# A change to a kernel

A Trainium2 kernel in raw Bass. Each change is traced through the code before it is run; then its result is given, and at the end why.

## The inputs

From the reference program:

~~~python
D_MODEL = 1024
BATCH = 1
SEQ = 2048
DEPTH = 2
DEC_BATCH = 8
DEC_SEQ = 1
PAST_LEN = 2048
PAGE_SIZE = 128
N_A = DEPTH // 2
N_B = DEPTH - N_A
N_HEADS = 16
HEAD_DIM = 64
N_KV = 2
GROUP = N_HEADS // N_KV
D_MAIN = N_HEADS * HEAD_DIM
D_RNN = D_MAIN
N_BLOCKS = 16
BLOCK_W = D_RNN // N_BLOCKS
CONV_W = 4
LRU_C = 8.0
WINDOW = 128
ROPE_THETA = 10000.0
N_MEM = 256
MEM_HEADS = 4
MEM_HD = 128
D_MEMW = MEM_HEADS * MEM_HD
D_IN = 2 * D_MAIN + 2 * D_MEMW
D_CAT = D_MAIN + D_MEMW
EPS = 1e-6
NEG = -1e30
kernel_name = "hawk_yoco_swa_sink_memxattn_step"
_drawn_inputs = setup_inputs
def setup_inputs(seed: int = 0) -> dict:
    key = jax.random.key(seed)
    ks = jax.random.split(key, 25)
    nrm = jax.random.normal
    a0 = jax.random.uniform(ks[20], (N_A, D_RNN), minval=0.9, maxval=0.999)
    return {
        'x_prompt': nrm(ks[0], (BATCH, SEQ, D_MODEL), jnp.float32),
        'x_sample': nrm(ks[1], (DEC_BATCH, DEC_SEQ, D_MODEL), jnp.float32),
        'cache_mem_k': nrm(ks[2], (DEPTH, DEC_BATCH, N_MEM, MEM_HEADS, MEM_HD), jnp.float32),
        'cache_mem_v': nrm(ks[3], (DEPTH, DEC_BATCH, N_MEM, MEM_HEADS, MEM_HD), jnp.float32),
        'state_lru_h': 0.5 * nrm(ks[4], (N_A, DEC_BATCH, D_RNN), jnp.float32),
        'state_conv': nrm(ks[5], (N_A, DEC_BATCH, CONV_W - 1, D_RNN), jnp.float32),
        'cache_win_k': nrm(ks[6], (DEC_BATCH, WINDOW, N_KV, HEAD_DIM), jnp.float32),
        'cache_win_v': nrm(ks[7], (DEC_BATCH, WINDOW, N_KV, HEAD_DIM), jnp.float32),
        'mem_prompt': nrm(ks[8], (BATCH, N_MEM, D_MODEL), jnp.float32),
        'norm_g': 1.0 + 0.05 * nrm(ks[9], (DEPTH, D_MODEL), jnp.float32),
        'w_in': nrm(ks[10], (DEPTH, D_MODEL, D_IN), jnp.float32) * D_MODEL ** -0.5,
        'w_out': nrm(ks[11], (DEPTH, D_CAT, D_MODEL), jnp.float32) * D_CAT ** -0.5,
        'mem_norm_g': 1.0 + 0.05 * nrm(ks[12], (DEPTH, D_MODEL), jnp.float32),
        'w_mem_kv': nrm(ks[13], (DEPTH, D_MODEL, 2 * D_MEMW), jnp.float32) * D_MODEL ** -0.5,
        'conv_w': nrm(ks[14], (N_A, CONV_W, D_RNN), jnp.float32) * CONV_W ** -0.5,
        'conv_b': 0.02 * nrm(ks[15], (N_A, D_RNN), jnp.float32),
        'lru_wa': nrm(ks[16], (N_A, N_BLOCKS, BLOCK_W, BLOCK_W), jnp.float32) * BLOCK_W ** -0.5,
        'lru_ba': 0.1 * nrm(ks[17], (N_A, D_RNN), jnp.float32),
        'lru_wx': nrm(ks[18], (N_A, N_BLOCKS, BLOCK_W, BLOCK_W), jnp.float32) * BLOCK_W ** -0.5,
        'lru_bx': 0.1 * nrm(ks[19], (N_A, D_RNN), jnp.float32),
        'lru_lambda': jnp.log(a0) - jnp.log1p(-a0),
        'kv_norm_g': 1.0 + 0.05 * nrm(ks[21], (D_MODEL,), jnp.float32),
        'w_kv': nrm(ks[22], (D_MODEL, 2 * N_KV * HEAD_DIM), jnp.float32) * D_MODEL ** -0.5,
        'sinks': 0.5 * nrm(ks[23], (N_B, N_HEADS), jnp.float32),
        'final_g': 1.0 + 0.05 * nrm(ks[24], (D_MODEL,), jnp.float32),
    }
def setup_inputs(seed=0):
    import zlib
    import numpy as np
    out = dict(_drawn_inputs(seed))
    spreads = {}
    factors = {}
    for name, (base, spread) in spreads.items():
        noise = np.random.default_rng([zlib.crc32(name.encode()), seed]).standard_normal(out[name].shape)
        drawn = base * np.exp(spread * noise) if base else spread * noise
        out[name] = __import__('jax').numpy.asarray(drawn.astype(out[name].dtype))
    for name, factor in factors.items():
        out[name] = (out[name] * factor).astype(out[name].dtype)
    return out
~~~

## The kernel

This version passes the check below. Parts that the changes do not touch are left out, as marked.

~~~python
import numpy as np
import concourse.bass as bass
from concourse import mybir
from contextlib import ExitStack
F32 = mybir.dt.float32
F32R = mybir.dt.float32r
ALU = mybir.AluOpType
ACT = mybir.ActivationFunctionType
AX_X = mybir.AxisListType.X
D = 1024
KT = D // 128
T = 2048
# ... lines 13 to 16 left out
NCH = T // CH
# ... lines 18 to 21 left out
NMH = 4
# ... lines 23 to 40 left out
class Mem:
    def __init__(self, nc, ctx):
# ... lines 43 to 96 left out
        self.kmt_d = nc.dram_tensor("kmt_scratch", (128, NMH * M), F32).ap()
# ... lines 98 to 106 left out
def start(nc, m, sem, A, outs):
# ... lines 108 to 128 left out
    kmt, vm = m.at("kmt0", [128, NMH, M], V0 + 40992), m.at("vm0", [128, 2, DMEM], V0 + 45088)
# ... lines 130 to 425 left out
def items(nc, m, sem, l, A, st, prior=None):
    P = f"it{l}_"
    names = ("w_hi w_lo b_done g_done b_free g_free kv_ld s_done m_ready e_done p_ready t_done pta_ready "
             "ptv_ready o_done z_ready gz_free n_done n_free zeros").split()
    names += ("ach uc_ready ri_done q2_ready sq_ready a_ready" if l == 0 else
              "cs_ld q_ready d_ready es_done x_cur kc_ld k_ready v_tr v_ready wk_t wk_r wk_out").split()
    B = {n: 0 for n in names}
    if l == 0:
        S = {n: sem(P + n) for n in names}
        loaded, row_stored = ([sem(f"{P}{n}{p}") for p in range(2)] for n in ("w_loaded", "row_stored"))
        stored = [sem(f"{P}stored{p}") for p in range(4)]
    else:
        S = {n: prior["S"][n] if n in prior["S"] else st[n] if n in st else sem(P + n) for n in names}
        loaded, row_stored, stored = prior["loaded"], prior["row_stored"], prior["stored"]
        B.update({n: NCH * NI for n in ("b_done", "g_done", "b_free", "g_free", "z_ready", "gz_free")},
                 **{n: NI for n in ("n_done", "n_free")}, w_hi=KT * NI, w_lo=KT * NI,
                 **{n: NCH * NMH for n in ("s_done", "m_ready", "p_ready", "t_done", "pta_ready", "ptv_ready", "o_done")},
                 e_done=4 * NCH * NMH, zeros=1, **st["ended"])
# ... lines 444 to 446 left out
    after = lambda n, count: (S[n], B[n] + count)
# ... lines 448 to 462 left out
    else:
# ... lines 464 to 466 left out
        kmt, vm = buf("kmt", [128, NMH, M], 41984), buf("vm", [128, 2, DMEM], 46080)
# ... lines 468 to 474 left out
    row_bank = {"kv": S3, "mem": S3, "main": S3 if l == 0 else T1}
    NP = (NI - NMH) // 2
    NW = NI + l
    first = {"kv": 0, "mem": l, "main": l + NMH}
    G = NMH * NCH
    def item(kind, i, p):
        return 2 * i + p + first[kind]
    def proj(kind, i, p, c):
        return NCH * item(kind, i, p) + c
    def chunk(kind, i, p, c):
        return NCH * (item(kind, i, p) - l) + c
    def before(i, p, c, n=1):
# ... lines 487 to 498 left out
    halves = (range(0, KT // 2), range(KT // 2, KT))
    def weights_act(act, w, ks=range(KT)):
        act.wait_ge(loaded[w % 2], loaded_0 + 16 * (w // 2 + 1))
        for k in ks:
            nc.scalar.activation(m.w_hi[w % 2][:, k, :], m.w_raw[w % 2][:, k, :], ACT.Copy,
                                 scale=m.prm[:, k, gain(w):gain(w) + 1]).then_inc(S["w_hi"], 1)
    def weights_low(v, w, ks=range(KT)):
        if w and 0 in ks:
            v.wait_ge(S["n_done"], B["n_done"] + w + 1)
        for k in ks:
            v.wait_ge(S["w_hi"], B["w_hi"] + KT * w + k + 1)
            nc.vector.scalar_tensor_tensor(m.w_lo[w % 2][:, k, :], m.w_raw[w % 2][:, k, :], m.prm[:, k, gain(w):gain(w) + 1],
                                           m.w_hi[w % 2][:, k, :].bitcast(F32), ALU.mult, ALU.subtract).then_inc(S["w_lo"], 1)
    def project(pe, kind, i, p, b, c, ready=None):
        ps, w = (PB, PG)[b], item(kind, i, p)
# ... lines 514 to 524 left out
    def project_samples(pe, kind, w):
        ps = row_bank[kind][:, 0:256]
        pe.wait_ge(S["n_free"], B["n_free"] + w + 1)
# ... lines 528 to 539 left out
    def evac_samples(act, kind, w):
# ... lines 541 to 544 left out
        nc.scalar.activation(row[w % 2][0:n, :], row_bank[kind][0:n, 0:256], ACT.Copy).then_inc(S["n_free"], 1)
    def store_samples(s, kind, w):
        n = 2 * NS if w == 0 else 128
        s.wait_ge(S["n_free"], B["n_free"] + w + 2)
        s.dma_start(m.srow_d[0:n, 256 * w:256 * w + 256], row[w % 2][0:n, :]).then_inc(row_stored[w % 2], 16)
    def of_samples(do, eng, kind, i, p):
        w = item(kind, i, p)
# ... lines 552 to 572 left out
    def store_z(s, kind, i, p, c):
        g = chunk(kind, i, p, c)
        s.wait_ge(S["z_ready"], B["z_ready"] + g + 1)
        s.dma_start(m.z_d[item(kind, i, p) - l, :, c * CH:(c + 1) * CH], gz[g % NG][:, :]).then_inc(stored[g % NG], 16)
# ... lines 577 to 640 left out
    def mem_act(act, between=None):
        for q, (i, p, c) in enumerate(MEM):
# ... lines 643 to 652 left out
            if c in (1, 2):
                weights_act(act, item("mem", i, p) + 1, halves[c - 1])
# ... lines 655 to 663 left out
    def mem_dve(v, chn):
        for q, (i, p, c) in enumerate(MEM):
# ... lines 666 to 671 left out
            if c in (2, 3):
                weights_low(v, item("mem", i, p) + 1, halves[c - 2])
    def mem_sp(s):
        for q, (i, p, c) in enumerate(MEM):
            if c == 0:
                w = item("mem", i, p)
# ... lines 678 to 698 left out
    def lru_pe(pe):
        for q in range(NL + 1):
            if q < NL:
                project(pe, "main", *LRU[q][:2], 0, q % 4)
# ... lines 703 to 706 left out
            if q < NL:
                project(pe, "main", *LRU[q][:2], 1, q % 4)
            if q == 0:
                mem_values(pe, *MEM[-1])
            if q < NL and q % 4 == 1:
                of_samples(project_samples, pe, "main", *LRU[q][:2])
# ... lines 713 to 727 left out
    def lru_act(act, ahead):
        chn = Chain(act, S["ach"])
        for q in range(NL + 2):
# ... lines 731 to 735 left out
            if q % 4 in (1, 2) and q < NL - 4:
                weights_act(act, item("main", *LRU[q][:2]) + 1, halves[q % 4 - 1])
            if q < NL:
                c = q % 4
                evac_branch(act, "main", *LRU[q], u_sb[:, 3 + c * CH:3 + (c + 1) * CH])
            if 1 <= q <= NL:
                lru_tanh(act, chn, q - 1)
            if q < NL:
                ahead["tiles_act"](act, q)
                evac_gate(act, "main", *LRU[q])
            ahead["weights_act"](act, q)
# ... lines 747 to 750 left out
            if q < NL and q % 4 == 1:
                of_samples(evac_samples, act, "main", *LRU[q][:2])
    def lru_conv(v, chn, q):
# ... lines 754 to 757 left out
        v.wait_ge(S["b_free"], B["b_free"] + proj("main", i, p, c) + 2)
# ... lines 759 to 770 left out
    def lru_scan(v, chn, q):
# ... lines 772 to 776 left out
        gate_result(v, "main", i, p, c, hh[c % 2][:, :])
        if c == NCH - 1:
            nc.vector.tensor_copy(m.out_t[:, 2 * i + p, 0:1], hh[c % 2][:, CH - 1:CH])
    def lru_dve(v, chn, ahead):
        for q in range(NL + 2):
# ... lines 782 to 786 left out
            if 1 <= q <= NL:
                gate_product(v, "main", *LRU[q - 1])
# ... lines 789 to 794 left out
            if q % 4 in (2, 3) and q < NL - 4:
                weights_low(v, item("main", *LRU[q][:2]) + 1, halves[q % 4 - 2])
# ... lines 797 to 802 left out
    def lru_sp(s, ahead):
        for q in range(NL + 2):
# ... lines 805 to 807 left out
            if q < NL and q % 4 == 0:
                i, p, c = LRU[q]
                w = item("main", i, p)
# ... lines 811 to 813 left out
                if q == 0:
                    s.wait_ge(S["p_ready"], B["p_ready"] + G)
                    load_bd(s, 0, 0)
                if (i, p) != (NP - 1, 1):
                    if q >= 4:
                        s.wait_ge(S["ri_done"], B["ri_done"] + q)
                    load_bd(s, i + p, 1 - p)
            if q == 0:
                store_z(s, "mem", *MEM[-2])
                store_z(s, "mem", *MEM[-1])
            if q >= 2:
                store_z(s, "main", *LRU[q - 2])
            if q < NL and q % 4 == 1:
                of_samples(store_samples, s, "main", *LRU[q][:2])
    def kv_flip(pe, c):
        pe.wait_ge(S["g_free"], B["g_free"] + c + 2)
        if c:
            pe.wait_ge(S["v_ready"], B["v_ready"] + c)
        for t in range(4):
            last = nc.tensor.transpose(T0[:, t * 128:(t + 1) * 128], vT[:, t * 128:(t + 1) * 128], m.ident[:, :])
        last.then_inc(S["v_tr"], 1)
    def kv_pe(pe, ready, free):
        for c in range(NCH):
            project(pe, "kv", 0, 0, 0, c, ready)
            free(pe, c)
            project(pe, "kv", 0, 0, 1, c)
            if c:
                kv_flip(pe, c - 1)
            if c == 1:
                of_samples(project_samples, pe, "kv", 0, 0)
    def kv_end_pe(pe):
        kv_flip(pe, NCH - 1)
        pe.wait_ge(S["k_ready"], B["k_ready"] + NCH)
        nc.tensor.transpose(T1[:, 0:128], kT[:, TT * 128:(TT + 1) * 128], m.ident[:, :]).then_inc(S["wk_t"], 1)
    def kv_act(act, behind):
        for c in range(NCH):
            if c:
                act.wait_ge(S["k_ready"], B["k_ready"] + c)
            evac_branch(act, "kv", 0, 0, c, kraw[:, :])
            act.wait_ge(S["g_done"], B["g_done"] + c + 1)
            if c:
                act.wait_ge(S["v_tr"], B["v_tr"] + c)
            nc.scalar.activation(vT[:, :], PG, ACT.Copy).then_inc(S["g_free"], 1)
            behind(act, c)
            if c:
                kv_values(act, c - 1)
            if c in (1, 2):
                weights_act(act, 1, halves[c - 1])
            if c == 1:
                of_samples(evac_samples, act, "kv", 0, 0)
    def kv_values(act, c):
        act.wait_ge(S["v_tr"], B["v_tr"] + c + 1)
        nc.scalar.activation(kV[:, 4 * c + 1:4 * c + 5, :], T0.rearrange("p (t e) -> p t e", t=4), ACT.Copy).then_inc(S["v_ready"], 1)
    def kv_end_act(act):
        kv_values(act, NCH - 1)
        act.wait_ge(S["wk_t"], B["wk_t"] + 1)
        nc.scalar.activation(wk[:, :], T1[:, 0:128], ACT.Copy).then_inc(S["wk_r"], 1)
    def kv_dve(v, chn):
        for c in range(NCH):
            v.wait_ge(S["b_free"], B["b_free"] + c + 2)
            chn.link(nc.vector.stream_shuffle(krot[:, :], kraw[:, :], PAIRS))
            v.wait_ge(S["kc_ld"], B["kc_ld"] + 16 * (c + 1))
            nc.vector.tensor_tensor(kraw[:, :], kraw[:, :], kcs[:, 0, :], ALU.mult)
            chn.link(nc.vector.tensor_tensor(krot[:, :], krot[:, :], kcs[:, 1, :], ALU.mult))
            nc.vector.tensor_tensor(kT[:, 128 + c * CH:128 + (c + 1) * CH], kraw[:, :], krot[:, :], ALU.add).then_inc(S["k_ready"], 1)
            if c in (2, 3):
                weights_low(v, 1, halves[c - 2])
    def kv_sp(s, outs):
        for c in range(NCH):
            if c:
                s.wait_ge(S["k_ready"], B["k_ready"] + c)
            s.dma_start(kcs[:, :, :], A["rope"][:, :, c * CH:(c + 1) * CH]).then_inc(S["kc_ld"], 16)
            if c == 1:
                of_samples(store_samples, s, "kv", 0, 0)
        s.wait_ge(S["wk_r"], B["wk_r"] + 1)
        s.dma_start(outs["wk_p"][0].rearrange("w g d -> w (g d)"), wk[:, :]).then_inc(S["wk_out"], 16)
        s.dma_start(outs["wv_p"][0].rearrange("w g d -> w (g d)"), kV[:, TT, :]).then_inc(S["wk_out"], 16)
    NQ = NCH * 2 * NP
    ipc = lambda q: (q // 8, q // 4 % 2, q % 4)
    def swa_flip(pe, q):
# ... lines 894 to 901 stand in the diff
        last.then_inc(S["t_done"], 1)
    def swa_scores(pe, q):
        c = q % NCH
        pe.wait_ge(S["q_ready"], B["q_ready"] + q + 1)
        if q:
            pe.wait_ge(S["m_ready"], B["m_ready"] + G + q)
        else:
            pe.wait_ge(S["z_ready"], B["z_ready"] + G)
            pe.wait_ge(S["n_free"], B["n_free"] + NMH + 3)
            pe.wait_ge(S["zeros"], B["zeros"] + 2)
            pe.wait_ge(S["k_ready"], B["k_ready"] + NCH)
            pe.wait_ge(S["v_ready"], B["v_ready"] + NCH)
        for t in range(4):
            for h in range(2):
                last = nc.tensor.matmul(m.bank[2 + 2 * h + t // 2][:, (t % 2) * 256:(t % 2 + 1) * 256],
                                        qf[q % 2][64 * h:64 * h + 64, t * 128:(t + 1) * 128],
                                        kT[64 * h:64 * h + 64, (4 * c + t) * 128:(4 * c + t + 2) * 128], start=True, stop=True)
        last.then_inc(S["s_done"], 1)
    def swa_values(pe, q):
        c = q % NCH
        pe.wait_ge(S["ptv_ready"], B["ptv_ready"] + G + q + 1)
        for t in range(4):
            for kt in range(2):
                for h in range(2):
                    last = nc.tensor.matmul(T0[64 * h:64 * h + 64, t * 128:(t + 1) * 128], kV[:, 4 * c + t + kt, 64 * h:64 * h + 64],
                                            PTs[:, h, kt, t * 128:(t + 1) * 128], start=(kt == 0), stop=(kt == 1))
        last.then_inc(S["o_done"], 1)
    def swa_pe(pe, tail):
        for q in range(NQ + 2):
            if q < NQ:
                project(pe, "main", *ipc(q)[:2], 0, q % 4)
            if q == 0:
                mem_flip(pe, *MEM[-1])
            if q >= 2:
                swa_flip(pe, q - 2)
            if 1 <= q <= NQ:
                swa_scores(pe, q - 1)
            if q < NQ:
                project(pe, "main", *ipc(q)[:2], 1, q % 4)
            else:
                tail(pe, q - NQ)
            if q == 0:
# ... lines 944 to 950 stand in the diff
        if q:
            act.wait_ge(S["t_done"], B["t_done"] + G + q)
        nc.scalar.activation(X[:, :, :], s_cur, ACT.Copy).then_inc(S["x_cur"], 1)
    def swa_exp(act, q):
        act.wait_ge(S["m_ready"], B["m_ready"] + G + q + 1)
        for j in range(8):
            e = nc.scalar.activation(X[:, j, :], X[:, j, :], ACT.Exp, bias=negm[:, j:j + 1], accum_out=rs[:, j:j + 1])
        e.then_inc(S["e_done"], 1)
        act.wait_ge(S["d_ready"], B["d_ready"] + q + 1)
        nc.scalar.activation(es, es, ACT.Exp).then_inc(S["es_done"], 1)
    def swa_act(act, ahead):
        for q in range(NQ + 2):
            if q == 0:
                mem_exp(act, *MEM[-1])
            if q < NQ:
                if q >= 1:
                    act.wait_ge(S["q_ready"], B["q_ready"] + q)
                evac_branch(act, "main", *ipc(q), qraw[:, :], SWA_SCALE)
            if 1 <= q <= NQ:
                swa_current(act, q - 1)
                ahead["weights_act"](act, q)
                swa_exp(act, q - 1)
            ahead["tiles_act"](act, q)
            if q < NQ:
                evac_gate(act, "main", *ipc(q))
# ... lines 976 to 984 stand in the diff
        if q:
            v.wait_ge(S["o_done"], B["o_done"] + G + q)
        for h in range(2):
            for a in range(2):
                r = nc.vector.tensor_tensor(PTs[:, h, a, :].rearrange("p (t k) -> p t k", t=4),
                                            (T0, T1)[h].rearrange("p (t k) -> p t k", t=4),
                                            m.tmask[:, a, :].unsqueeze(1).broadcast_to([128, 4, 128]), ALU.mult)
        r.then_inc(S["ptv_ready"], 1)
    def swa_rope(v, chn, q):
        x, y = qraw[:, :], qf[q % 2][:, :]
        v.wait_ge(S["b_free"], B["b_free"] + proj("main", *ipc(q)) + 2)
        if q >= 2:
            v.wait_ge(S["s_done"], B["s_done"] + G + q - 1)
        chn.link(nc.vector.stream_shuffle(y, x, PAIRS))
        v.wait_ge(S["cs_ld"], B["cs_ld"] + 16 * (q + 1))
        nc.vector.tensor_tensor(x, x, cs[:, 0, :], ALU.mult)
        chn.link(nc.vector.tensor_tensor(y, y, cs[:, 1, :], ALU.mult))
        nc.vector.tensor_tensor(y, x, y, ALU.add).then_inc(S["q_ready"], 1)
    def swa_max(v, chn, q):
        p, c = q // 4 % 2, q % NCH
        if c == 0:
            nc.vector.tensor_copy(sk[p][:, 0:1], m.sink_bc[:, q // 4:q // 4 + 1])
            chn.link(nc.vector.tensor_copy(sk[p][:, 1:2], m.sink_bc[:, 8 + q // 4:9 + q // 4]))
            chn.link(nc.vector.tensor_scalar(nsk[p], sk[p], -1.0, None, ALU.mult))
        v.wait_ge(S["x_cur"], B["x_cur"] + q + 1)
        pick = m.pick[:, :].bitcast(mybir.dt.int32)
        if c == 0:
            halves = X[:, :, :].rearrange("p (h t) k -> p h t k", h=2)
            prev = s_prev.rearrange("p (h t) k -> p h t k", h=2)
            for h in range(2):
                nc.vector.copy_predicated(halves[:, h, 0, :], pick, m.neg.broadcast_to([128, 128]))
                r = nc.vector.copy_predicated(halves[:, h, 1:4, :], pick.unsqueeze(1).broadcast_to([128, 3, 128]), prev[:, h, 1:4, :])
        else:
            r = nc.vector.copy_predicated(X[:, :, :], pick.unsqueeze(1).broadcast_to([128, 8, 128]), s_prev)
        chn.link(r)
        chn.link(nc.vector.tensor_reduce(mx[:, :], X[:, :, :], AX_X, ALU.max, negate=True))
        nc.vector.tensor_tensor(negm.rearrange("p (h t) -> p h t", h=2), mx.rearrange("p (h t) -> p h t", h=2), bc(nsk[p], 4), ALU.min).then_inc(S["m_ready"], 1)
        v.wait_ge(S["m_ready"], B["m_ready"] + G + q + 1)
        nc.vector.tensor_tensor(es.rearrange("p (h t) -> p h t", h=2), negm.rearrange("p (h t) -> p h t", h=2),
                                bc(sk[p], 4), ALU.add).then_inc(S["d_ready"], 1)
    def swa_norm(v, chn, q):
        v.wait_ge(S["e_done"], B["e_done"] + NCH * NMH * 4 + q + 1)
        v.wait_ge(S["es_done"], B["es_done"] + q + 1)
        chn.link(nc.vector.tensor_tensor(sden, rs[:, :], es[:, :], ALU.add))
        chn.link(nc.vector.reciprocal(rinv[:, :], sden))
        nc.vector.tensor_tensor(X[:, :, :], X[:, :, :], bc(rinv, 128), ALU.mult).then_inc(S["p_ready"], 1)
    def swa_result(v, q):
        v.wait_ge(S["o_done"], B["o_done"] + G + q + 1)
        gate_result(v, "main", *ipc(q), T0)
    def swa_dve(v, chn, ahead):
        for q in range(NQ + 2):
            if q == 0:
                mem_head(v, chn, G - 1)
            if q >= 2:
                swa_weights(v, q - 2)
            if q < NQ:
                swa_rope(v, chn, q)
            if 1 <= q <= NQ:
                swa_max(v, chn, q - 1)
            if q == 0:
                mem_result(v, *MEM[-1])
            if q >= 2:
                swa_result(v, q - 2)
            if 1 <= q <= NQ:
                swa_norm(v, chn, q - 1)
# ... lines 1050 to 1057 stand in the diff
                s.wait_ge(S["q_ready"], B["q_ready"] + q)
            else:
                s.wait_ge(S["s_done"], B["s_done"] + G)
                s.wait_ge(S["m_ready"], B["m_ready"] + G)
            s.dma_start(cs[:, :, :], A["rope"][:, :, q % 4 * CH:(q % 4 + 1) * CH]).then_inc(S["cs_ld"], 16)
        for q in range(NQ + 2):
            ahead["weights_sp"](s, q)
            if q < NQ and q % 4 == 0 and q < NQ - 4:
                w = item("main", *ipc(q)[:2])
                s.wait_ge(S["g_done"], B["g_done"] + NCH * w)
                load_w(s, w + 1)
            if q == 0:
                table(0)
                store_z(s, "mem", *MEM[-2])
                store_z(s, "mem", *MEM[-1])
            if q + 1 < NQ:
                table(q + 1)
            ahead["tiles_sp"](s, q)
# ... lines 1076 to 1082 stand in the diff
            act.sem_inc(S[n], 1)
    def free_gate(v):
        v.sem_inc(S["gz_free"], 1)
    def z_all_stored(eng):
        for p in range(NG):
            eng.wait_ge(stored[p], stored_0[p] + 16 * (NCH * NI // NG))
    def rows_all_stored(s):
        for p in range(2):
            s.wait_ge(row_stored[p], row_stored_0 + 16 * ((NW + 1 - p) // 2))
    return dict(S=S, after=after, z_all_stored=z_all_stored, rows_all_stored=rows_all_stored, G=G, NG=NG, NQ=NQ, NW=NW, PB=PB, PG=PG, loaded=loaded, stored=stored, row_stored=row_stored, load_w=load_w, z_stored=z_stored,
                weights_low=weights_low, weights_act=weights_act, free_banks=free_banks, free_gate=free_gate,
                mem_pe=mem_pe, mem_act=mem_act, mem_dve=mem_dve, mem_sp=mem_sp,
                lru_pe=lru_pe, lru_act=lru_act, lru_dve=lru_dve, lru_sp=lru_sp,
                swa_pe=swa_pe, swa_act=swa_act, swa_dve=swa_dve, swa_sp=swa_sp,
                kv_pe=kv_pe, kv_end_pe=kv_end_pe, kv_act=kv_act, kv_end_act=kv_end_act, kv_dve=kv_dve, kv_sp=kv_sp,
                kmt=kmt, vm=vm, zeroed=u_sb if l == 0 else (kT, kV))
def samples(nc, m, sem, l, A, outs, it, prior=None):
    P = f"sm{l}_"
    names = "rows_ld rows_tr rows_ev k_ld v_ld qd_zero qd_r sc_d mx_r ex_d pr_r pt_d pt_e pv_d pv_e ov_d zs_r".split()
    signals = {n: sem(P + n) for n in names} if l == 0 else prior["signals"]
    rows_ld, rows_tr, rows_ev, k_ld, v_ld, qd_zero, qd_r, sc_d, mx_r, ex_d, pr_r, pt_d, pt_e, pv_d, pv_e, ov_d, zs_r = (signals[n] for n in names)
    one, all_, n1, nz = 32 * l, 16 * NS * l, l, 3 * l
    N = NMH * NS
    V, H = m.V0 + 50176, m.V0 + (16384 if l == 0 else 32768)
    NR_ = NI + l
    rows = m.at(P + "rows", [128, 256 * NR_], H)
    qd = m.at(P + "qd", [128, N * N], H)
    places = [(m.HI3, m.LO3)[b // 4] + 4096 * (b % 4) if l == 0 else m.V0 + 4096 * b for b in range(NS)]
    kb = [m.at(P + f"k{b}", [128, NMH, M], places[b]) for b in range(NS)]
    vb = [m.at(P + f"v{b}", [128, 2, DMEM], places[b]) for b in range(NS)]
    z2 = m.at(P + "z2", [128, NI, 40], V, F32R)
    zs_hi, zs_lo = z2[:, :, 0:NS], z2[:, :, 32:32 + NS]
    pT = m.at(P + "pT", [128, 2, 128], V + 1920)
    pr, ov = m.at(P + "pr", [128, M], m.V0 + 41984), m.at(P + "ov", [128, 2, DMEM], m.V0 + 41984)
    gz = m.at(P + "gz", [128, NI, NS], V + 2944)
    st = m.at(P + "st", [128, 16], V + 3328)
    A6, A7 = m.bank[6], m.bank[7]
    flip = A6[:, 0:2 * NI * NS].rearrange("p (n b s) -> p n b s", n=NI, b=2)
    u = m.bs[:, NMH:NI, :]
    if l == 0:
        gate_ld, gate_uc, gate_d, gate_sum, gate_th, gate_arg, gate_ex, q2_r, q2_sq, st_t, st_e, st_out = (sem(P + s) for s in
            "gate_ld gate_uc gate_d gate_sum gate_th gate_arg gate_ex q2_r q2_sq st_t st_e st_out".split())
        a = lambda name, k: m.at(P + name, [128, KT, NS], H + 12288 + 256 * k)
        uc, t1, thr, thi, ea, et, m1, a2, q2, h = (a(s, k) for k, s in enumerate(("uc", "t1", "thr", "thi", "ea", "et", "m1", "a2", "q2", "h")))
        bd = m.at(P + "bd", [128, KT, 2, 64], m.V0 + 46080)
        states = m.at(P + "states", [20, D], m.V0 + 46080)
        R, I = (A7[:, 64 * b:64 * b + 64].rearrange("p (k s) -> p k s", k=KT) for b in range(2))
        stt = m.prm[:, :, R_ST:R_ST + 24].rearrange("p k (s c) -> p k s c", c=3)
        col = lambda j: bc(m.prm[:, :, j], NS)
        dv = lambda j: bc(m.dvp[:, :, j], NS)
    else:
        win_ld, win_v, win_cs, win_new, win_q, win_sc, win_st, win_tr, win_mx, win_ex, win_pr, win_ptd, win_pt, win_pv, win_out = (sem(P + s) for s in
            "win_ld win_v win_cs win_new win_q win_sc win_st win_tr win_mx win_ex win_pr win_ptd win_pt win_pv win_out".split())
        kw = m.at(P + "kw", [128, NS, W], m.LO3 + 4096)
        vw = m.at(P + "vw", [128, NS, 128], m.LO3 + 8192)
        a = lambda name, shape, k: m.at(P + name, shape, m.LO3 + 12288 + 512 * k)
        q0, qr, q1, qs = (a(n, [128, KT + 1, NS], k) for k, n in zip((0, 1, 2, 7), ("q0", "qr", "q1", "qs")))
        vn = m.at(P + "vn", [NS, 128], V + 3392)
        cs = m.at(P + "cs", [128, 2], m.LO3 + 12288 + 512 * 3 + 384)
        sT, wp, wpT = (a(n, [128, 128], 4 + k) for k, n in enumerate(("sT", "wp", "wpT")))
        W4, W5 = m.bank[4], m.bank[5]
    def sp(s, step):
        if step == 0:
            it["rows_all_stored"](s)
            s.wait_ge(*it["after"]("z_ready", NI * NCH))
            it["z_all_stored"](s)
            s.dma_start(rows[0:2 * NS, 0:256], m.srow_d[0:2 * NS, 0:256]).then_inc(rows_ld, 16)
            s.dma_start(rows[:, 256:256 * NR_], m.srow_d[:, 256:256 * NR_]).then_inc(rows_ld, 16)
            for b in range(NS):
                s.dma_start(kb[b][:, :, :], A["cache_mem_k"][l, b]).then_inc(k_ld, 16)
            if l == 0:
                for q, w in enumerate(("lru_wa", "lru_wx")):
                    for r in range(2):
                        s.dma_start(bd[64 * r:64 * r + 64, :, q, :], A[w][0].rearrange("(k r) c d -> r c k d", r=2)[r]).then_inc(gate_ld, 16)
                s.dma_start(outs["conv_s"][0, :, 0:2, :], A["state_conv"][0, :, 1:3, :]).then_inc(st_out, 16)
            else:
                s.dma_start(kw[:, :, 0:W - 1], A["cache_win_k"][:, :, 1:W]).then_inc(win_ld, 16)
                s.dma_start(vw[0:W - 1, :, :], A["cache_win_v"][:, 1:W].rearrange("b w g d -> w b (g d)")).then_inc(win_ld, 16)
                s.dma_start(cs[:, :], A["rope"][:, :, T], allow_slow_non_contiguous=True).then_inc(win_cs, 16)
        if step == 2:
# ... lines 1163 to 1187 left out
    def pe(pe, step):
# ... lines 1189 to 1257 left out
        if step == 5:
            pe.wait_ge(pv_e, 2 * n1 + 2)
            for s in range(2):
                for h in range(NMH):
# ... lines 1262 to 1268 left out
    def act(act, step):
        if step == 0:
            act.wait_ge(rows_tr, n1 + 1)
            nc.scalar.activation(m.bs[:, :, :], flip[:, :, 0, :], ACT.Copy)
            if l == 1:
                nc.scalar.activation(q0[:, 0:KT, :], flip[:, NMH:NI, 0, :], ACT.Copy)
# ... lines 1275 to 1297 left out
    def dve(v, c, step):
        tt = nc.vector.tensor_tensor
        if step == 0:
# ... lines 1301 to 1320 left out
            for j in range(4):
                for s in range(2):
                    o = 256 * j + 132 * s
                    r = nc.vector.tensor_copy(qd[:, o:o + 100:33], m.bs[:, 0:NMH, 4 * s + j])
            r.then_inc(qd_r, 1)
        if step == 1:
# ... lines 1327 to 1352 left out
            if l == 0:
# ... lines 1354 to 1358 left out
                tt(m.zs[:, NMH:NI, :], gz[:, NMH:NI, :], h[:, :, :], ALU.mult).then_inc(zs_r, 1)
# ... lines 1360 to 1374 left out
        if step == 4:
            if l == 1:
                v.wait_ge(win_pv, 1)
                tt(m.zs[:, NMH:NI, :], gz[:, NMH:NI, :], W4[:, 0:64].rearrange("p (b j) -> p j b", b=NS), ALU.mult).then_inc(zs_r, 1)
            v.wait_ge(pv_d, n1 + 1)
            nc.vector.tensor_copy(ov[:, 1, :], A7[:, :]).then_inc(pv_e, 1)
        if step == 5:
            v.wait_ge(ov_d, n1 + 1)
            for s in range(2):
                for e in range(NMH):
# ... lines 1385 to 1394 left out
def output(nc, m, sem, l, A, outs, it, sm, prior=None):
    P = f"op{l}_"
    V0 = m.V0
    after, NW = it["after"], it["NW"]
# ... lines 1399 to 1436 left out
    def weights_act(act, g):
        act.wait_ge(w_ld[g], w_0 + 16)
        for k in range(4 * g, 4 * g + 4):
            nc.scalar.activation(m.wo_hi[:, k, :], m.wo_raw[:, k, :], ACT.Copy).then_inc(whi, 1)
# ... lines 1441 to 1479 left out
    def ahead_weights_act(act, q):
        if 29 <= q <= 31:
            weights_act(act, q - 29)
# ... lines 1483 to 1488 left out
    ahead = dict(weights_sp=ahead_weights_sp, tiles_sp=ahead_tiles_sp, rows_sp=ahead_rows_sp, weights_act=ahead_weights_act,
# ... lines 1490 to 1597 left out
    def flip(pe, u):
# ... lines 1599 to 1601 left out
        else:
            pe.wait_ge(*after("n_free", NW + 1))
# ... lines 1604 to 1629 left out
    def half(pe, t, h):
# ... lines 1631 to 1635 left out
        if t == 1 and h == 0:
            pe.wait_ge(*(after("a_ready", 32) if l == 0 else after("m_ready", it["G"] + it["NQ"])))
# ... lines 1638 to 1673 left out
def build(nc, A, outs):
    with ExitStack() as ctx:
# ... lines 1676 to 1702 left out
        with nc.Block() as block:
# ... lines 1704 to 1737 left out
            def _(act):
                it0["free_banks"](act)
                st["scalar"](act)
                it0["weights_act"](act, 0)
# ... lines 1742 to 1744 left out
                def last(act):
                    it1["weights_act"](act, 0)
# ... lines 1747 to 1755 left out
            def _(v):
# ... lines 1757 to 1759 left out
                it0["weights_low"](v, 0)
# ... lines 1761 to 1763 left out
                op0["vector"](v, c, lambda v: it1["weights_low"](v, 0))
# ... lines 1765 to 1793 left out
_OUTS = [("y_p", (1, T, D)), ("y_s", (NS, 1, D)), ("mem_k", (2, 1, M, NMH, 128)), ("mem_v", (2, 1, M, NMH, 128)),
# ... lines 1795 to 1808 left out
def columns(l):
    mem = [np.concatenate([np.arange(128) + o + 128 * j for o in (2 * D, 2 * D + DMEM)]) for j in range(NMH)]
# ... lines 1811 to 1817 left out
def kernel(**inputs):
# ... lines 1819 to 1829 left out
    ranks = [[D + 128 * k + np.arange(128) for k in range(NMH)] + r for r in ([128 * k + np.arange(128) for k in range(8)], heads)]
# ... lines 1831 to 1846 left out
~~~

## The check

Each version is built for the chip and then run in the instruction-level simulator with its race detector on. The run must end, and the outputs must be finite and agree with the reference within bounds. A version can fail by a data race, a semaphore race, a deadlock, NaN or inf, wrong values, a read of memory that it has not written, or a refusal by the build. The simulator fills memory that was never written with NaN and refuses most reads of bytes that still belong to an earlier tile.

## Change 1, to the kernel above

~~~diff
--- before.py
+++ after.py
@@ -894,8 +894,8 @@
         pe.wait_ge(S["p_ready"], B["p_ready"] + G + q + 1)
         if q:
             pe.wait_ge(S["z_ready"], B["z_ready"] + G + q)
-        if q % 4 == 0 and q < NQ - 4:
-            pe.wait_ge(S["n_free"], B["n_free"] + NMH + q // 4 + 4)
+        if q == 0 or (q % 4 == 3 and q < NQ - 4):
+            pe.wait_ge(S["n_free"], B["n_free"] + NMH + (q + 1) // 4 + 4)
         for h in range(2):
             for t in range(4):
                 last = nc.tensor.transpose((T0, T1)[h][:, t * 128:(t + 1) * 128], X[:, 4 * h + t, :], m.ident[:, :])
@@ -944,7 +944,7 @@
                 mem_values(pe, *MEM[-1])
             if q >= 2:
                 swa_values(pe, q - 2)
-            if q < NQ and q % 4 == 1:
+            if q < NQ and q % 4 == 0:
                 of_samples(project_samples, pe, "main", *ipc(q)[:2])
     def swa_current(act, q):
         act.wait_ge(S["s_done"], B["s_done"] + G + q + 1)
@@ -976,9 +976,9 @@
             if q == 0:
                 mem_flip_act(act, *MEM[-1])
                 act.wait_ge(S["o_done"], B["o_done"] + G)
-            if q % 4 in (1, 2) and q < NQ - 4:
-                weights_act(act, item("main", *ipc(q)[:2]) + 1, halves[q % 4 - 1])
-            if q < NQ and q % 4 == 1:
+            if q % 4 in (0, 1) and q < NQ - 4:
+                weights_act(act, item("main", *ipc(q)[:2]) + 1, halves[q % 4])
+            if q < NQ and q % 4 == 0:
                 of_samples(evac_samples, act, "main", *ipc(q)[:2])
     def swa_weights(v, q):
         v.wait_ge(S["t_done"], B["t_done"] + G + q + 1)
@@ -1050,8 +1050,8 @@
             ahead["dve"](v, q)
             if q < NQ:
                 gate_product(v, "main", *ipc(q))
-            if q % 4 in (2, 3) and q < NQ - 4:
-                weights_low(v, item("main", *ipc(q)[:2]) + 1, halves[q % 4 - 2])
+            if q % 4 in (1, 2) and q < NQ - 4:
+                weights_low(v, item("main", *ipc(q)[:2]) + 1, halves[q % 4 - 1])
     def swa_sp(s, ahead):
         def table(q):
             if q:
@@ -1076,7 +1076,7 @@
             ahead["rows_sp"](s, q)
             if q >= 2:
                 store_z(s, "main", *ipc(q - 2))
-            if q < NQ and q % 4 == 1:
+            if q < NQ and q % 4 == 0:
                 of_samples(store_samples, s, "main", *ipc(q)[:2])
     def free_banks(act):
         for n in ("b_free", "g_free", "n_free"):
~~~

### Trace

**Step 1. The diff, hunk by hunk.**
1. `swa_flip`: the `n_free` wait moves from q = 0, 4, ..., 24 to q = 0 and q % 4 == 3 with `q < NQ - 4`. Its value becomes `NMH + (q + 1) // 4 + 4`. It guards T0/T1.
2. `swa_pe`: `project_samples` (T1[:, 0:256]) moves from q % 4 == 1 to 0.
3. `swa_act`: the halves of `weights_act` move from trips 1, 2 to 0, 1, and `evac_samples` moves from 1 to 0 (w_hi, row, `n_free`).
4. `swa_dve`: the halves of `weights_low` move from trips 2, 3 to 1, 2 (w_lo, `n_done`, `w_hi`).
5. `swa_sp`: `store_samples` moves from trip 1 to 0 (row, `row_stored`).

**Step 2. Constants.** `ahead_weights_act` runs to q = 31, and `ipc` divides q by 8, which agrees with NQ = 32. Then NCH = 4 and NP = 4, so NI = 12, and with l = 1, NW = 13. NMH = 4. Main items are w = 5 to 12, and main item a starts at trip q = 4a.

**Step 3. What `n_free` counts.** `evac_samples` adds 1 per sample row block. `free_banks` adds 1 once, at the start of layer 0. Layer 0 adds 12, so layer 1 begins at 13 = B + 1, with B["n_free"] = NI = 12. `store_samples` waits for `B + w + 2`, so block w leaves B + w + 2. The last block, w = 12, leaves B + 14. The output's `flip` waits in layer 0 for `after("n_free", NW + 1)`, which is 13, the count at which layer 1 begins. `rows_all_stored` expects 7 + 6 = 13 stores, one per block.

**Step 4. A disagreement to resolve.** The old flip(0) runs in trip 2 and waited for B + 8. Block 5, if done in trip 1, gives only B + 7. The old `swa_scores(0)` waited for B + 7, before trip 1's sample call. Both would block if a call did exactly its own block.

The passing code therefore runs one block ahead: the call for item w handles block w + 1, the first call handles two, and the last none. Other lines fit this. `weights_low(w)` waits for `n_done` B + w + 1, meaning that block w is finished before w_lo of item w is made. The old flip wait also excluded the last item through `q < NQ - 4`. The body of `of_samples` is left out, but the totals of step 3 stand independently of its order. Main item a thus leaves B + a + 8 for a = 0 to 6, ending at B + 14.

**Step 5. T1 at the first trip.** In trip 0 PE issues `mem_flip`, the gate projection, `mem_values`, then the sample projection into T1. Has the T1 reader of `mem_flip` finished? The lines of `mem_values` and its output bank are left out, so this stays open. The next T1 writer is flip(0) in trip 2, which waits for B + 4 + 0 + 4 = B + 8, the count after item 0's call. That side is guarded.

**Step 6. T1 at a middle trip, q = 4.** PE runs flip(2), scores(3), the gate projection and values(2). The last waits for `ptv_ready` G + 3, which DVE raises after its reads of T0 and T1 in `swa_weights(2)`. The sample projection follows on the same queue, so T1 has been read. ACT's `evac_samples` then reads T1. The next flip is flip(3) in trip 5, with q % 4 == 3, and waits for B + 4 + 1 + 4 = B + 9. Item 1's call leaves B + 9. This placement holds.

**Step 7. Weights.** Does `weights_act` at q % 4 == 0 overwrite w_hi still in use? It writes the half for item w + 1 into the buffer of item w - 1. On ACT it follows `evac_gate` of item w, chunk 0, whose projection follows every projection of item w - 1 on PE. The Trainium skill says that matmuls complete in program order, so the readers have ended.

`weights_low(w + 1)` in trip 1 waits for `n_done` B + w + 2, which the sample call in trip 0 supplies. It also waits for each `w_hi` count. The first half's ACT work is in trip 0 and the second half's in trip 1, one trip before DVE needs each. The load waits for `g_done` NCH * w, and item w - 1 has supplied that. No cycle appears here.

**Step 8. Store order.** On SP the moved store follows `table(q + 1)`, which waits for `q_ready` q + 1. In trip 0 that comes from `swa_rope(0)`, which needs PE's branch projection and ACT's evacuation, not the store. The store then waits for the matching `n_free`. This closes.

**Step 9. The last flips that wait.** The old condition gave its largest q as 24, with threshold B + 4 + 6 + 4 = B + 14. The new condition admits q = 3, 7, 11, 15, 19, 23, 27, since 27 < 28. Thresholds:
- q = 23: B + 4 + 6 + 4 = B + 14, reached by item 6's call in trip 24, before flip(23) in trip 25.
- q = 27: (27 + 1) // 4 = 7, so B + 4 + 7 + 4 = B + 15.

Can anything supply B + 15? Trip 28 is the last item's call. Under the ahead reading it does nothing. Even if it did block 12, that block leaves B + 14 by its own store wait.

flip(27) is issued in trip 29, before scores(28), the gate projection of q = 29, and all later PE work. PE stops at that wait. ACT and DVE then lack `t_done` G + 28, DVE's `swa_weights(27)` never passes, and the output phase never receives its tiles. An extra increment in the left-out `ahead` functions is the only escape, and no printed line suggests one.

**Step 10. Weighing.** The one-sided bound was carried over: `q < NQ - 4` excluded item 7 when the test was q % 4 == 0, but with q % 4 == 3 it lets q = 27 through. The value wanted, B + 15, exceeds the total B + 14 on every schedule. The trip 0 question about T1 is only possible and rests on unseen lines. The forecast is a hang: PE waits for ever on `n_free` in flip(27).

Verdict before the run: it deadlocks (chance of passing: 4 in 100).

### Result

The version deadlocked.

~~~text
DeadlockException: Deadlock detected!
simulate(): machine quiescent with 33 timeline(s) still parked — deadlock:
  core 0 I-1163: parked on SemWait { wait: SyncWait { sync_type: semaphore, id: 213, ant_name: Some("op0_whi"), wait_mode: sem_ge_imm, wait_value: Some(13), wait_reg: None }, receive_overhead_ns: 35 }
  core 0 I-17006: parked on SemWait { wait: SyncWait { sync_type: semaphore, id: 155, ant_name: Some("it0_n_free"), wait_mode: sem_ge_imm, wait_value: Some(27), wait_reg: None }, receive_overhead_ns: 29 }
[cut]
~~~

## Trying a fix

Step 9 found this fault. The message's `it0_n_free` wait for 27 is `B["n_free"]` 12 plus 15, the wait of `swa_flip(27)`; the total is 26. A repair has to exclude q = 27 and keep q = 23, whose threshold 26 is reached.

~~~diff
--- before.py
+++ after.py
@@ -895,5 +895,5 @@
         if q:
             pe.wait_ge(S["z_ready"], B["z_ready"] + G + q)
-        if q == 0 or (q % 4 == 3 and q < NQ - 4):
+        if q == 0 or (q % 4 == 3 and q < NQ - 5):
             pe.wait_ge(S["n_free"], B["n_free"] + NMH + (q + 1) // 4 + 4)
         for h in range(2):
~~~

With NQ = 32 the bound admits q = 3 to 23, whose thresholds run to B + 14, the available total. Trip 28 likely makes no sample block, so flip(27) needs no such guard. The parked `op0_whi` wait should clear once ACT passes trip 29. The remaining risk is T1 in trip 0: if the left-out `mem_values` writes T1, the moved projection could race with `mem_result`. The `z_ready` wait in `swa_scores(0)`, placed before banks 2 to 5, suggests otherwise. Chance of passing: 79 in 100.

The patched version passed the check.

The run shows that the wait of flip(27) was the only one that could not be met, and that the parked `op0_whi` wait cleared with it. The patch is a cure: it removes only that wait and keeps every move of the change. That trip 28 makes no sample block follows from the counts: flip(23) passes its wait for the full total in trip 25, before trip 28. The forecast's remark on `mem_values` was a guess at left-out lines. The simulator reported no race in trip 0; the version was not run on a chip. The hunks were not tested one by one.

## Why change 1 failed

A wait for a count above the total of increments is never met; this is code arithmetic, and a chip would hang as well. Before the change, `q % 4 == 0` together with `q < NQ - 4` ended the guarded flips at q = 24, whose wait asks for the full total. With that total reached, every evacuation of T1 has ended, so flip(27) needs no guard.

The trace in hindsight. Step 9 decided it, with the total from step 3. Step 4 inferred the order inside `of_samples`, whose body is left out, but the total does not need it. The failed run settles step 9's doubt about an extra increment in the left-out `ahead` functions: none let the wait pass. Step 5 left the T1 reader in trip 0 open. The patched version keeps that placement and the simulator reported no race there; the deciding lines remain unprinted.

To carry over. When a guarded wait moves to another residue of the loop index, list the last index that the old upper bound now admits and compare its threshold with the total number of increments.
